# Reordering the last down-projection units of an expert pair, with the activation transposes, hi/lo copies and next-group gather that surround them

A Trainium2 kernel in raw Bass, reviewed for correctness before it was run.

## The reference

~~~python
import jax, jax.numpy as jnp
from jax import lax
import numpy as np
D_MODEL = 1024
BATCH = 1
SEQ = 256
DEPTH = 2
CHUNK = 64
N_MIXERS = 2
LRU_WIDTH = D_MODEL
LRU_BLOCKS = 8
LRU_BLOCK = LRU_WIDTH // LRU_BLOCKS
CONV_WIDTH = 4
LRU_C = 8.0
FOX_HEADS = 16
FOX_HEAD_DIM = D_MODEL // FOX_HEADS
Q_BLOCK = 2 * CHUNK
D_FF = 7 * D_MODEL // 2
N_EXPERTS = 8
TOP_K = 2
RMS_EPS = 1e-6
N_LRU = (DEPTH + 1) // 2
N_FOX = DEPTH // 2
N_DENSE = (DEPTH + 1) // 2
N_MOE = DEPTH // 2
kernel_name = "hybrid_rglru_fox_moe_trunk"
def rms_norm(x, g):
    xf = x.astype(jnp.float32)
    y = xf * lax.rsqrt(jnp.mean(xf * xf, axis=-1, keepdims=True) + RMS_EPS)
    return (y * g.astype(jnp.float32)).astype(x.dtype)
def _lin_combine(c1, c2):
    a1, b1 = c1
    a2, b2 = c2
    return a1 * a2, a2 * b1 + b2
def rg_lru_mixer(h, w_in, conv_w, conv_b, w_a, b_a, w_x, b_x, log_lambda, w_out):
    B, S, _ = h.shape
    proj = h @ w_in
    y_branch, x_branch = jnp.split(proj, 2, axis=-1)
    y_branch = jax.nn.gelu(y_branch)
    xc = lax.conv_general_dilated(
        x_branch, conv_w[:, None, :].astype(x_branch.dtype), window_strides=(1,),
        padding=[(CONV_WIDTH - 1, 0)], dimension_numbers=('NWC', 'WIO', 'NWC'),
        feature_group_count=LRU_WIDTH) + conv_b
    xb = xc.reshape(B, S, LRU_BLOCKS, LRU_BLOCK)
    r = jax.nn.sigmoid(jnp.einsum('bshi,hij->bshj', xb, w_a).reshape(B, S, LRU_WIDTH) + b_a)
    gi = jax.nn.sigmoid(jnp.einsum('bshi,hij->bshj', xb, w_x).reshape(B, S, LRU_WIDTH) + b_x)
    log_a = -LRU_C * r.astype(jnp.float32) * jax.nn.softplus(-log_lambda.astype(jnp.float32))
    a = jnp.exp(log_a)
    mult = jnp.sqrt(-jnp.expm1(2.0 * log_a))
    b = mult * (gi * xc).astype(jnp.float32)
    _, hseq = lax.associative_scan(_lin_combine, (a, b), axis=1)
    return (hseq.astype(h.dtype) * y_branch) @ w_out
def fox_mixer(h, w_in, b_f, q_gain, k_gain, w_out):
    B, S, D = h.shape
    proj = h @ w_in
    q, k, v, g, f = jnp.split(proj, [D, 2 * D, 3 * D, 4 * D], axis=-1)
    q = rms_norm(q.reshape(B, S, FOX_HEADS, FOX_HEAD_DIM), q_gain)
    k = rms_norm(k.reshape(B, S, FOX_HEADS, FOX_HEAD_DIM), k_gain)
    v = v.reshape(B, S, FOX_HEADS, FOX_HEAD_DIM)
    log_f = jax.nn.log_sigmoid(f.astype(jnp.float32) + b_f.astype(jnp.float32))
    F = jnp.cumsum(log_f, axis=1).transpose(0, 2, 1)
    qh = q.transpose(0, 2, 1, 3)
    kh = k.transpose(0, 2, 1, 3)
    vh = v.transpose(0, 2, 1, 3)
    nb = S // Q_BLOCK
    q_blocks = qh.reshape(B, FOX_HEADS, nb, Q_BLOCK, FOX_HEAD_DIM).transpose(2, 0, 1, 3, 4)
    F_blocks = F.reshape(B, FOX_HEADS, nb, Q_BLOCK).transpose(2, 0, 1, 3)
    key_pos = jnp.arange(S)
    scale = FOX_HEAD_DIM ** -0.5
    def attend(args):
        qb, Fq, blk = args
        s = jnp.einsum('bhqd,bhkd->bhqk', qb, kh, preferred_element_type=jnp.float32) * scale
        s = s + Fq[..., None] - F[:, :, None, :]
        q_pos = blk * Q_BLOCK + jnp.arange(Q_BLOCK)
        s = jnp.where(key_pos[None, :] <= q_pos[:, None], s, -jnp.inf)
        p = jax.nn.softmax(s, axis=-1)
        return jnp.einsum('bhqk,bhkd->bhqd', p.astype(vh.dtype), vh)
    o = lax.map(attend, (q_blocks, F_blocks, jnp.arange(nb)))
    o = o.transpose(1, 0, 3, 2, 4).reshape(B, S, D)
    o = o * jax.nn.sigmoid(g)
    return o @ w_out
def swiglu(h, w_gate, w_up, w_down):
    return (jax.nn.silu(h @ w_gate) * (h @ w_up)) @ w_down
def moe_swiglu(h, router, w_gate, w_up, w_down):
    B, S, D = h.shape
    t = h.reshape(B * S, D)
    logits = (t @ router).astype(jnp.float32)
    top_v, top_i = lax.top_k(logits, TOP_K)
    w = jax.nn.softmax(top_v, axis=-1)
    combine = jnp.sum(jax.nn.one_hot(top_i, N_EXPERTS, dtype=jnp.float32) * w[..., None], axis=1)
    out = jnp.zeros_like(t)
    for e in range(N_EXPERTS):
        out = out + combine[:, e:e + 1].astype(t.dtype) * swiglu(t, w_gate[e], w_up[e], w_down[e])
    return out.reshape(B, S, D)
def setup_inputs(seed: int = 0) -> dict:
    key = jax.random.key(seed)
    ks = jax.random.split(key, 24)
    f32 = jnp.float32
    nrm = lambda k, shape, s: jax.random.normal(k, shape, f32) * s
    D = D_MODEL
    u = jax.random.uniform(ks[8], (N_LRU, LRU_WIDTH), f32, minval=0.9, maxval=0.999)
    a0 = u ** (1.0 / LRU_C)
    log_lambda = jnp.log(a0) - jnp.log1p(-a0)
    return {
        "x": nrm(ks[0], (BATCH, SEQ, D), 1.0),
        "norm_mix": 1.0 + nrm(ks[1], (DEPTH, D), 0.01),
        "norm_ffn": 1.0 + nrm(ks[2], (DEPTH, D), 0.01),
        "lru_w_in": nrm(ks[3], (N_LRU, D, 2 * LRU_WIDTH), D ** -0.5),
        "lru_conv_w": nrm(ks[4], (N_LRU, CONV_WIDTH, LRU_WIDTH), CONV_WIDTH ** -0.5),
        "lru_conv_b": nrm(ks[5], (N_LRU, LRU_WIDTH), 0.01),
        "lru_w_a": nrm(ks[6], (N_LRU, LRU_BLOCKS, LRU_BLOCK, LRU_BLOCK), LRU_BLOCK ** -0.5),
        "lru_b_a": nrm(ks[7], (N_LRU, LRU_WIDTH), 0.01),
        "lru_w_x": nrm(ks[9], (N_LRU, LRU_BLOCKS, LRU_BLOCK, LRU_BLOCK), LRU_BLOCK ** -0.5),
        "lru_b_x": nrm(ks[10], (N_LRU, LRU_WIDTH), 0.01),
        "lru_log_lambda": log_lambda,
        "lru_w_out": nrm(ks[11], (N_LRU, LRU_WIDTH, D), LRU_WIDTH ** -0.5),
        "fox_w_in": nrm(ks[12], (N_FOX, D, 4 * D + FOX_HEADS), D ** -0.5),
        "fox_b_f": jax.random.uniform(ks[13], (N_FOX, FOX_HEADS), f32, minval=1.0, maxval=6.0),
        "fox_q_gain": 1.0 + nrm(ks[14], (N_FOX, FOX_HEAD_DIM), 0.01),
        "fox_k_gain": 1.0 + nrm(ks[15], (N_FOX, FOX_HEAD_DIM), 0.01),
        "fox_w_out": nrm(ks[16], (N_FOX, D, D), D ** -0.5),
        "ffn_w_gate": nrm(ks[17], (N_DENSE, D, D_FF), D ** -0.5),
        "ffn_w_up": nrm(ks[18], (N_DENSE, D, D_FF), D ** -0.5),
        "ffn_w_down": nrm(ks[19], (N_DENSE, D_FF, D), D_FF ** -0.5),
        "moe_router": nrm(ks[20], (N_MOE, D, N_EXPERTS), D ** -0.5),
        "moe_w_gate": nrm(ks[21], (N_MOE, N_EXPERTS, D, D_FF), D ** -0.5),
        "moe_w_up": nrm(ks[22], (N_MOE, N_EXPERTS, D, D_FF), D ** -0.5),
        "moe_w_down": nrm(ks[23], (N_MOE, N_EXPERTS, D_FF, D), D_FF ** -0.5),
    }
def reference(x, norm_mix, norm_ffn, lru_w_in, lru_conv_w, lru_conv_b, lru_w_a, lru_b_a,
              lru_w_x, lru_b_x, lru_log_lambda, lru_w_out, fox_w_in, fox_b_f, fox_q_gain,
              fox_k_gain, fox_w_out, ffn_w_gate, ffn_w_up, ffn_w_down, moe_router,
              moe_w_gate, moe_w_up, moe_w_down):
    for i in range(DEPTH):
        j = i // 2
        hn = rms_norm(x, norm_mix[i])
        if i % N_MIXERS == 0:
            x = x + rg_lru_mixer(hn, lru_w_in[j], lru_conv_w[j], lru_conv_b[j], lru_w_a[j],
                                 lru_b_a[j], lru_w_x[j], lru_b_x[j], lru_log_lambda[j], lru_w_out[j])
        else:
            x = x + fox_mixer(hn, fox_w_in[j], fox_b_f[j], fox_q_gain[j], fox_k_gain[j], fox_w_out[j])
        hn = rms_norm(x, norm_ffn[i])
        if i % 2 == 0:
            x = x + swiglu(hn, ffn_w_gate[j], ffn_w_up[j], ffn_w_down[j])
        else:
            x = x + moe_swiglu(hn, moe_router[j], moe_w_gate[j], moe_w_up[j], moe_w_down[j])
    return x
_drawn_inputs = setup_inputs
def setup_inputs(seed=0):
    import zlib
    import numpy as np
    out = dict(_drawn_inputs(seed))
    spreads = {}
    factors = {'lru_b_a': 8.0, 'lru_b_x': 4.031, 'fox_q_gain': 4.012, 'fox_k_gain': 4.042}
    for name, (base, spread) in spreads.items():
        noise = np.random.default_rng([zlib.crc32(name.encode()), seed]).standard_normal(out[name].shape)
        drawn = base * np.exp(spread * noise) if base else spread * noise
        out[name] = __import__('jax').numpy.asarray(drawn.astype(out[name].dtype))
    for name, factor in factors.items():
        out[name] = (out[name] * factor).astype(out[name].dtype)
    return out
~~~

## The kernel before

This version passed the check below.

Parts that the change does not touch are left out, as marked.

~~~python
from contextlib import ExitStack
import concourse.bass as bass
from concourse import mybir
P = 128
D = 1024
KT = D // P
T = 256
TT = T // P
F = 3584
CW = 512
UK = 4
FC = F // CW
H = 16
HD = D // H
E = 8
CONV = 4
LRU_C = 8.0
EPS = 1e-6
NEG = -1e30
BIG = 3e38
HR = 4
LR = 3
RR = 6
FFN_UNITS = FC * 6
N_IN = 8
N_FFN = N_IN + 4
N_FOX = N_FFN + FFN_UNITS
N_FOXOUT = N_FOX + 16
N_MOE = N_FOXOUT + 4
PAIR_UNITS = 2 * FFN_UNITS
RING, SPLIT, RUN = 10, 3, 2
SKIP = 14
TURNS = (PAIR_UNITS + PAIR_UNITS // SKIP) // RING
assert TURNS * RING == PAIR_UNITS + PAIR_UNITS // SKIP and FFN_UNITS % SPLIT == 0
F32 = mybir.dt.float32
F32R = mybir.dt.float32r
I32 = mybir.dt.int32
ALU = mybir.AluOpType
ACT = mybir.ActivationFunctionType
AX_X = mybir.AxisListType.X
def base(c):
    return 0 if c == 0 else 4 + 6 * (c - 1)
def down(c):
    return base(c + 1) + 4 if c < FC - 1 else FFN_UNITS - 2
PAIRS = 4
PAIR_W = [2 * CW, 2 * CW, 2 * CW, CW]
PAIR_U = [w // CW * 2 for w in PAIR_W]
def turns(steps, jobs=(1, 0)):
    for b in range(0, len(steps), RUN):
        for job in jobs:
            for n in steps[b:b + RUN]:
                yield job, n
def pair_table(opening=False):
    units, place = [], {}
    def stage(kind, p, steps, jobs=(1, 0)):
        width = D if kind == "D" else PAIR_W[p]
        tiles = UK * CW // width
        row, col = (p * 2 * UK, 0) if kind == "D" else (0, p * 2 * CW)
        for job, n in turns(steps, jobs):
            place[kind, job, p, n] = len(units)
            units.append((job, "GUD".index(kind), row + n * tiles, col, width))
    for p in range(PAIRS):
        steps = range(PAIR_U[p])
        if p == 0 and opening:
            for kind, job, few in OPENING_STEPS:
                stage(kind, p, few, (job,))
            continue
        stage("G", p, steps)
        if p:
            stage("D", p - 1, range(0, 2))
        stage("U", p, steps)
        if p:
            stage("D", p - 1, range(2, PAIR_U[p - 1]))
    stage("D", PAIRS - 1, range(PAIR_U[PAIRS - 1]), (0, 1))
    assert len(units) == PAIR_UNITS == len(place)
    return units, place
OPENING_STEPS = (("G", 0, range(4)), ("G", 1, range(2)), ("U", 0, range(4)), ("G", 1, range(2, 4)),
                 ("U", 1, range(4)))
TABLE, PLACE = pair_table()
TABLE_0, PLACE_0 = pair_table(True)
HEAVY, HEAVY_0 = ([i for i, unit in enumerate(table) if unit[0] == 0] for table in (TABLE, TABLE_0))
FIRST = 1
def at(count, per, i):
    return count if i is None else i * per + count
PLACES = (2, 3, 4, 5, 9, 7, 0, 1, 8, 6)
def slot(i):
    return PLACES[(i + i // SKIP) % RING]
LANDED = [sum(slot(j) == slot(i) for j in range(i + 1)) for i in range(PAIR_UNITS)]
PER_SLOT = [sum(slot(i) == s for i in range(PAIR_UNITS)) for s in range(RING)]
def last_in_slot(i):
    return max(j for j in range(i - PAIR_UNITS, i) if slot(j % PAIR_UNITS) == slot(i))
class Group:
    def __init__(self, i, ahead=0, opening=False):
        self.i, self.ahead, self.m0 = i, ahead, N_MOE + ahead * PAIR_UNITS
        self.table, self.place, self.heavy = (TABLE_0, PLACE_0, HEAVY_0) if opening else (TABLE, PLACE, HEAVY)
    def units(self, n):
        return at(self.m0 + n, PAIR_UNITS, self.i)
    def nth(self, n, per=1):
        return at(per * self.ahead + n, per, self.i)
    def twice(self, n):
        return at(2 * self.ahead + n, 2, self.i)
    def col(self, later=0):
        return at(2 * (self.ahead + later), 2, self.i)
    def unit(self, kind, job, p, n):
        return self.place[kind, job, p, n % PAIR_U[p]]
    def landed(self, i):
        per = PER_SLOT[slot(i)]
        return at(16 * (LANDED[i] + self.ahead * per), 16 * per, self.i)
    def split(self, n):
        return at(N_MOE + self.ahead * FFN_UNITS + n, FFN_UNITS, self.i)
def freed(group, q):
    return (HEAVY[q - SPLIT] - PAIR_UNITS if q < SPLIT else group.heavy[q - SPLIT]) + 1
def last_dense(place):
    turn, of = (place, RR) if place < RR else (place - RR, LR) if place < RR + LR else (0, HR)
    return max(n for n in range(N_MOE) if n % of == turn)
HEAVY_DONE = PLACE["D", 0, PAIRS - 1, PAIR_U[PAIRS - 1] - 1] + 1
OPENING, SECOND = Group(0, 0, True), Group(0, 1)
AHEAD = [i for i in HEAVY_0 if i < RING]
BOTH = E // 2
LOOPS, LOOPS_MAX = BOTH - 3, E - 3
NC = 2 * E
def hybrid_trunk(nc, x, norm_mix, norm_ffn, lru_w_in, lru_conv_w, lru_conv_b, lru_w_a, lru_b_a, lru_w_x, lru_b_x,
                 lru_log_lambda, lru_w_out, fox_w_in, fox_b_f, fox_q_gain, fox_k_gain, fox_w_out, ffn_w_gate,
                 ffn_w_up, ffn_w_down, moe_router, moe_w_gate, moe_w_up, moe_w_down, out):
    with ExitStack() as ctx:
        def sem(name):
            return ctx.enter_context(nc.semaphore(name))
        def sb(name, shape, dt=F32, where=None):
            return (where or ctx).enter_context(nc.sbuf_tensor(name, shape, dt))
        ps = ctx.enter_context(nc.psum_tensor("ps", [P, 8, CW], F32))
        with ExitStack() as w3:
            ring = sb("ring", [P, RING, UK * CW], where=w3)
        with ExitStack() as w4:
            lows = sb("lows", [P, RING, UK * CW], F32R, where=w4)
        raw = sb("raw", [P, RR, UK * CW])
        wlo = sb("wlo", [P, LR, UK * CW], F32R)
        whi = sb("whi", [P, HR, UK * CW], F32R)
        X = sb("X", [P, TT, D])
        with ExitStack() as r3:
            rows3 = sb("rows3", [P, 3 * D], where=r3)
        with ExitStack() as l3:
            yl_hi, yl_lo = (sb(s, [P, CW], F32R, where=l3) for s in ("yl_hi", "yl_lo"))
            sb("yl_gap", [P, D], where=l3)
            xl = sb("xl", [P, KT, HD], where=l3)
# ... lines 145 to 166 left out
        PAR_CONVW, PAR_CONVB, PAR_BA, PAR_BX, PAR_LAM, PAR_MIX, PAR_FFN = 0, 32, 40, 48, 56, 64, 80
        GAIN = [PAR_MIX, PAR_FFN, PAR_MIX + KT, PAR_FFN + KT]
# ... lines 169 to 198 left out
        with ExitStack() as a3:
# ... lines 200 to 204 left out
            V = sb("V", [P, TT, D], where=a3)
            pT = sb("pT", [P, 2, 4, P], where=a3)
        with ExitStack() as a4:
# ... lines 208 to 217 left out
            S = sb("S", [P, TT, 2 * P], F32R, where=a4)
            ST = sb("ST", [P, 2, T], F32R, where=a4)
# ... lines 220 to 240 left out
        O_BANKS = (4, 5, 6, 7)
        X_BANKS = (1, 4)
        T_BANK0 = (0, 4, 0, 0)
        LEFT, RIGHT = range(UK), range(UK, KT)
        T_BANK = (0, 4)
# ... lines 246 to 271 left out
        m_yhi, m_silu, m_thi, m_ST, m_xh = (sem(s) for s in ("m_yhi", "m_silu", "m_thi", "m_ST", "m_xh"))
        m_ylo, m_acc, m_act, m_tlo, m_S, m_xl, m_col, m_fin = (
            sem(s) for s in ("m_ylo", "m_acc", "m_act", "m_tlo", "m_S", "m_xl", "m_col", "m_fin"))
        m_xs, l_silu, l_act, l_T, l_copied = (sem(s) for s in ("m_xs", "l_silu", "l_act", "l_T", "l_copied"))
        arrived = [sem(f"arrived{i}") for i in range(RING)]
        out_done, sumsq_v, par_in2, ff_T = sem("out_done"), sem("sumsq_v"), sem("par_in2"), sem("ff_T")
# ... lines 278 to 415 left out
        def _(act):
# ... lines 417 to 650 left out
                return ps[:, bank:bank + 4].rearrange("p b n -> p (b n)").rearrange("p (k c) -> p k c", c=2 * P)
            def gathered_hi(group):
                act.wait_ge(m_gat, group.nth(1, 2))
                nc.scalar.activation(xg_hi[:], pair_view()[:, :, 0:P], ACT.Copy)
                nc.scalar.activation(xl[:], pair_view()[:, :, P:P + HD], ACT.Copy).then_inc(m_xh, 1)
            def gathered_lo(group):
                act.wait_ge(m_gat, group.nth(2, 2))
                nc.scalar.activation(xg_lo[:], pair_view(0 if group is OPENING else 4)[:, :, 0:P], ACT.Copy).then_inc(m_xl, 1)
            def y_to_hi(job, done, weighed):
                act.wait_ge(used, done)
                act.wait_ge(m_ST, weighed)
                nc.scalar.activation(y_hi[job], both(0) if job == 0 else ps[:, 2], ACT.Copy,
                                     scale=weight[:, job:job + 1]).then_inc(m_yhi, 1)
            def silu(group, p):
                act.wait_ge(used, group.units(group.unit("G", 0, p, -1) + 1))
                nc.scalar.activation(gt[:, 0:PAIR_W[p]], both(4, PAIR_W[p]), ACT.Silu).then_inc(m_silu, 1)
            def act_T_hi(group, p):
                bank = T_BANK[p > 0]
                act.wait_ge(m_T, group.nth(p + 1, PAIRS))
                nc.scalar.activation(aT_hi[:, p % 2].rearrange("p a s -> p (a s)")[:, 0:PAIR_W[p]],
                                     both(bank, PAIR_W[p]), ACT.Copy).then_inc(m_thi, 1)
            def light_silu(group, p):
                n = PAIR_W[p] // 2
                act.wait_ge(used, group.units(group.unit("G", 1, p, -1) + 1))
                nc.scalar.activation(gl[:, 0:n], ps[:, 6, 0:n], ACT.Silu).then_inc(l_silu, 1)
            def light_T_copy(group, p):
                act.wait_ge(l_T, group.nth(p + 1, PAIRS))
                nc.scalar.activation(light_T(p), light_T_bank(p), ACT.Copy).then_inc(l_copied, 1)
            def selection_T(group):
                act.wait_ge(m_TS, group.nth(1))
                if group is not OPENING:
                    act.wait_ge(m_scat[1], group.nth(0))
                nc.scalar.activation(ST[:].rearrange("p j t -> p (j t)"), ps[:, 0], ACT.Copy)
                nc.scalar.activation(weight[:], ps[:, 1, 0:6:3], ACT.Copy).then_inc(m_ST, 1)
            def gathered(group, following):
                gathered_hi(following)
                hi_to(PAIR_UNITS - 1, group)
                nxt[0] = 0
                hi_to(HEAVY[0], following)
                gathered_lo(following)
            def opening_silus(group):
                unit = group.unit
                hi_to(unit("U", 0, 0, 1), group)
                silu(group, 0)
                hi_to(unit("U", 0, 0, -1), group)
                light_silu(group, 0)
                selection_T(group)
            def pair(group, following):
                unit = group.unit
                if group is OPENING:
                    opening_silus(group)
                else:
                    nxt[0] = 1
                    y_to_hi(0, group.units(HEAVY_DONE - PAIR_UNITS), group.nth(0))
                    hi_to(4, group)
                    y_to_hi(1, group.units(0), group.nth(0))
                    hi_to(5, group)
                for p in range(group is OPENING, PAIRS):
                    if p == 1:
                        hi_to(unit("G", 0, 1, 0) + 2, group)
                        act_T_hi(group, 0)
                        hi_to(unit("G", 0, 1, 0) + 3, group)
                        light_T_copy(group, 0)
                    hi_to(unit("G", 1, p, -1) + 3, group)
                    light_silu(group, p)
                    hi_to(unit("G", 0, p, -1) + 3, group)
                    silu(group, p)
                    if p == 0:
                        hi_to(unit("U", 0, 0, -1) + 3, group)
                        selection_T(group)
                    else:
                        ahead = 3 if p < PAIRS - 1 else 2
                        hi_to(unit("D", 1, p - 1, 3) + ahead, group)
                        light_T_copy(group, p)
                        hi_to(unit("D", 0, p - 1, 2) + ahead, group)
                        act_T_hi(group, p)
                hi_to(unit("D", 0, 2, 3) + 3, group)
                if following is None:
                    hi_to(PAIR_UNITS - 1, group)
                else:
                    gathered(group, following)
            act.wait_ge(w_diff, 1)
            nc.scalar.activation(tv[:, 3], tv[:, 2], ACT.Exp).then_inc(w_exp, 1)
            gathered_hi(OPENING)
            gathered_lo(OPENING)
            pair(OPENING, SECOND)
            pair(SECOND, Group(0, 2))
            act.wait_ge(counted, 1)
            loops = act.value_load(nblk_i[0:1, 0:1], min_val=LOOPS, max_val=LOOPS_MAX)
            with act.Fori(0, loops) as n:
                pair(Group(n, 2), Group(n, 3))
            last = Group(loops, 2)
            pair(last, None)
            y_to_hi(0, last.units(HEAVY_DONE), last.nth(1))
            y_to_hi(1, last.units(PAIR_UNITS), last.nth(1))
        @block.tensor
        def _(pe):
            mm = nc.tensor.matmul
            def tokens_unit(m, b, src, k0, tiles, dst, first, last, steps=range(UK), between=None):
                pe.wait_ge(lo_done, at(m, FFN_UNITS, b))
                for k in steps:
                    for t in range(tiles):
                        hi, lo = src(k0 + k, t)
                        mm(dst(t), hi, whi[:, m % HR, k * CW:(k + 1) * CW], start=first and k == 0, stop=False)
                        mm(dst(t), hi, wlo[:, m % LR, k * CW:(k + 1) * CW], start=False, stop=False)
                        ins = mm(dst(t), lo, whi[:, m % HR, k * CW:(k + 1) * CW], start=False, stop=last and k == UK - 1)
                        if between is not None:
                            between(k * tiles + t)
                    if k == UK - 1:
                        ins.then_inc(used, 1)
            def landed_unit(bank):
                pe.wait_ge(landed[0], 16)
                for c in range(4):
                    dst = ps[:, bank + c // 2, (c % 2) * T:(c % 2 + 1) * T]
                    for k in range(UK):
                        if c == 0:
                            pe.wait_ge(h_f_done, k + 1)
                        ins = mm(dst, raw[:, 0, k * CW + c * P:k * CW + (c + 1) * P], h_f[:, k],
                                 start=k == 0 and c % 2 == 0, stop=False, skip_group_check=True)
                ins.then_inc(used, 1)
            def weights_unit(m, bank, half, columns=range(4)):
                pe.wait_ge(lo_done, m)
                for c in columns:
                    dst = ps[:, bank + c // 2, (c % 2) * T:(c % 2 + 1) * T]
                    for k in range(UK):
                        kk = half * UK + k
                        wh, wl = (w[:, m % n, k * CW + c * P:k * CW + (c + 1) * P] for w, n in ((whi, HR), (wlo, LR)))
                        mm(dst, wh, hT_hi[:, kk], start=half == 0 and k == 0 and c % 2 == 0, stop=False,
                           skip_group_check=True)
                        mm(dst, wh, hT_lo[:, kk], start=False, stop=False, skip_group_check=True)
                        ins = mm(dst, wl, hT_hi[:, kk], start=False, stop=half == 1 and k == UK - 1,
                                 skip_group_check=True)
                if c == 3:
                    ins.then_inc(used, 1)
            def transposes(src, done, banks=(0, 1, 2, 3), k0=0):
                for n, bank in enumerate(banks):
                    for k in range(2):
                        for t in range(TT):
                            ins = nc.tensor.transpose(ps[:, bank, k * T + t * P:k * T + (t + 1) * P],
                                                      src(t, k0 + 2 * n + k), ident[:])
                    ins.then_inc(done, 1)
            def of_xn(t, k):
                return xn[:, t, k * P:(k + 1) * P]
            def stream_transposes(r, half):
                pe.wait_ge(x_done, 2 * r - 1 + half)
                bank = T_BANK0[r] + 2 * half
                transposes(lambda t, k: X[:, t, k * P:(k + 1) * P], xn_T, (bank, bank + 1), UK * half)
            def of_hT(k, t):
# ... lines 799 to 1126 left out
            def act_transposes(group, p):
                bank = T_BANK[p > 0]
                pe.wait_ge(m_act, group.nth(p + 1, PAIRS))
                for a in range(PAIR_W[p] // P):
                    ins = nc.tensor.transpose(ps[:, bank + a // 4, a % 4 * P:(a % 4 + 1) * P],
                                              paired_rows(gt, a), ident[:])
                ins.then_inc(m_T, 1)
            def light_transposes(group, p):
                pe.wait_ge(l_act, group.nth(p + 1, PAIRS))
                for a in range(PAIR_W[p] // P // 2):
                    ins = nc.tensor.transpose(ps[:, 3, a * P:(a + 1) * P], paired_rows(gl, a), ident[:])
# ... lines 1138 to 1163 left out
                ins.then_inc(used, 1)
            def half_unit(group, kind, job, p, n):
                i = group.unit(kind, job, p, n)
                row = group.table[i][2]
                edge = (n == 0, n == PAIR_U[p] - 1)
                if job == 0:
                    heavy_unit(group, i, lambda k: (xg_hi[:, row + k], xg_lo[:, row + k]), 4, *edge)
                else:
                    light_unit(group, i, lambda k: xl[:, row + k], 6 if kind == "G" else 7, *edge)
            def down_unit(group, job, p, n):
                i = group.unit("D", job, p, n)
                edge = (p == 0 and n == 0, p == PAIRS - 1 and n == PAIR_U[p] - 1)
                if job == 0:
                    heavy_unit(group, i, lambda k: (aT_hi[:, p % 2, 2 * n + k], aT_lo[:, p % 2, 2 * n + k]), 0, *edge)
                else:
                    light_unit(group, i, lambda k: aTl[:, p % 2, 2 * n + k], 2, *edge)
            def opening_units(group):
                pe.wait_ge(m_xl, 1)
                for kind, job, few in OPENING_STEPS:
                    if job == 1:
                        pe.wait_ge(m_xs, 1)
                    elif kind == "U":
                        pe.wait_ge(m_silu, 1)
                    for n in few:
                        half_unit(group, kind, job, 0, n)
                        if (kind, job, n) == ("U", 0, 1):
                            pe.wait_ge(m_col, 1)
                            selection_transposes(group)
            def pair(group, following):
                pe.wait_ge(m_xh, group.nth(1))
                if group is OPENING:
                    opening_units(group)
                else:
                    pe.wait_ge(m_xs, group.nth(1))
                for p in range(group is OPENING, PAIRS):
                    for job, n in turns(range(PAIR_U[p])):
                        if p and n == 0 and job == 1:
                            pe.wait_ge(l_silu, group.nth(p, PAIRS))
                        if p == 0 and n == 0 and job == 0:
                            pe.wait_ge(m_xl, group.nth(1))
                        if p and n == 0 and job == 0:
                            pe.wait_ge(*((m_act, group.nth(1, PAIRS)) if p == 1 else (m_tlo, group.nth(p, PAIRS))))
                        if p == 1 and n == 0 and job == 0:
                            pe.wait_ge(m_ST, group.nth(1))
                            act_transposes(group, 0)
                        half_unit(group, "G", job, p, n)
                        if p == 1 and n == 0 and job == 0:
                            if group is not OPENING:
                                pe.wait_ge(m_acc, group.twice(2))
                            light_transposes(group, 0)
                    if p == 0:
                        pe.wait_ge(m_ylo, group.twice(0))
                        pe.wait_ge(m_ST, group.nth(0))
                        scatter(0)
                    else:
                        for job, n in turns(range(0, 2)):
                            if n == 0:
                                pe.wait_ge((m_tlo, l_copied)[job], group.nth(p, PAIRS))
                            down_unit(group, job, p - 1, n)
                    for job, n in turns(range(PAIR_U[p])):
                        if p and n == 0 and job == 1:
                            pe.wait_ge(l_act, group.nth(p, PAIRS))
                        if n == 0 and job == 0:
                            pe.wait_ge(m_silu, group.nth(p + 1, PAIRS))
                        half_unit(group, "U", job, p, n)
                        if p == 0 and n == 1 and job == 0:
                            pe.wait_ge(m_acc, group.twice(1))
                            selection_transposes(group)
                    if p == 0:
                        scatter(1)
                    else:
                        for job, n in turns(range(2, 4)):
                            down_unit(group, job, p - 1, n)
                            if n == 3 and job == 1:
                                light_transposes(group, p)
                            if n == 2 and job == 0:
                                act_transposes(group, p)
                pe.wait_ge(l_copied, group.nth(PAIRS, PAIRS))
                pe.wait_ge(m_tlo, group.nth(PAIRS, PAIRS))
                if following is not None:
                    gather(following, 0)
                for job, n in turns(range(2), (0, 1)):
                    down_unit(group, job, PAIRS - 1, n)
                    if following is not None and job == 0 and n == 0:
                        pe.wait_ge(m_xh, following.nth(1))
                        gather(following, 1)
            pe.wait_ge(hn_hi_done, 2)
            gather(OPENING, 0)
            pe.wait_ge(hn_lo_done, 2)
            gather(OPENING, 1)
            pe.wait_ge(m_xh, 1)
            for n in range(6):
                mm(ps[:, 4 + n % 2, 0:T], ident_r[:], mask_r[:], start=True, stop=True)
            pair(OPENING, SECOND)
            pair(SECOND, Group(0, 2))
            pe.wait_ge(counted, 1)
            loops = pe.value_load(nblk_i[0:1, 0:1], min_val=LOOPS, max_val=LOOPS_MAX)
            with pe.Fori(0, loops) as n:
                pair(Group(n, 2), Group(n, 3))
            last = Group(loops, 2)
            pair(last, None)
            pe.wait_ge(m_ST, last.nth(1))
            for job in range(2):
                pe.wait_ge(m_ylo, last.twice(1 + job))
                for j in range(2):
                    for t in range(TT):
                        ins = scatter_one(4 + 2 * j + t, job, j, t)
                        if job == 1:
                            ins.then_inc(m_scat[j], 1)
        @block.vector
        def _(dve):
            links = [0]
            def mark(ins):
                links[0] += 1
                ins.then_inc(chain, 1)
            def settle():
                dve.wait_ge(chain, links[0])
            def link(ins):
                mark(ins)
                settle()
            nxt = [1]
            def lo_to(n, group=None):
                if group is None:
                    while nxt[0] <= min(n, N_MOE - 1):
                        m = nxt[0]
                        dve.wait_ge(hi_done, m)
                        if m >= LR:
                            dve.wait_ge(used, m - LR + 1)
                        nc.vector.tensor_tensor(wlo[:, m % LR], raw[:, m % RR], whi[:, m % HR].bitcast(F32),
                                                ALU.subtract).then_inc(lo_done, 1)
                        nxt[0] += 1
                    return
                while nxt[0] < FFN_UNITS and group.heavy[nxt[0]] <= n:
                    q, i = nxt[0], group.heavy[nxt[0]]
                    dve.wait_ge(hi_done, group.split(q))
                    nc.vector.tensor_tensor(lows[:, slot(i)], ring[:, slot(i)],
                                            whi[:, 1 + q % SPLIT].bitcast(F32), ALU.subtract).then_inc(lo_done, 1)
                    nxt[0] += 1
            def mean_squares(r):
                nc.vector.tensor_tensor_reduce(xn[:, 1], X[:, 1], X[:, 1], 1.0, 0.0, ALU.mult, ALU.add,
                                               ss[:, 2 * r + 1:2 * r + 2]).then_inc(sumsq_v, 1)
                dve.wait_ge(sumsq, r + 1)
                dve.wait_ge(sumsq_v, r + 1)
                nc.vector.tensor_scalar(ms[:, 2 * r:2 * r + 2], ss[:, 2 * r:2 * r + 2], 1.0 / D, EPS, ALU.mult, ALU.add
                                        ).then_inc(ms_done, 1)
            def stream_mean_squares(r, half):
                dve.wait_ge(sumsq, 4 * r - 1 + 2 * half)
                m = ms[:, 2 * r:2 * r + 2]
                if half == 0:
                    link(nc.vector.tensor_scalar(m, ssh[:, r % 2, 0], 1.0 / D, EPS, ALU.mult, ALU.add))
                else:
                    nc.vector.scalar_tensor_tensor(out=m, in0=ssh[:, r % 2, 1], scalar=1.0 / D, in1=m, op0=ALU.mult,
                                                   op1=ALU.add).then_inc(ms_done, 1)
            def transposed_lo(r, ks=range(KT)):
# ... lines 1318 to 1697 left out
                                               scalar=weight[:, job:job + 1], in1=y_hi[job].bitcast(F32),
                                               op0=ALU.mult, op1=ALU.subtract).then_inc(m_ylo, 1)
            def accumulate(j, group):
                dve.wait_ge(m_scat[j], group.nth(0))
                xj = X[:, :, j * CW:(j + 1) * CW]
                nc.vector.tensor_tensor(xj, ps[:, 2 * j:2 * j + 2], xj, ALU.add).then_inc(m_acc, 1)
            def product(group, p):
                n, bank = PAIR_W[p], 4
                dve.wait_ge(used, group.units(group.unit("U", 0, p, -1) + 1))
                dve.wait_ge(m_silu, group.nth(p + 1, PAIRS))
                nc.vector.tensor_tensor(gt[:, 0:n], gt[:, 0:n], both(bank, n), ALU.mult).then_inc(m_act, 1)
            def act_T_lo(group, p):
                n, bank = PAIR_W[p], T_BANK[p > 0]
                dve.wait_ge(m_thi, group.nth(p + 1, PAIRS))
                nc.vector.tensor_tensor(aT_lo[:, p % 2].rearrange("p a s -> p (a s)")[:, 0:n], both(bank, n),
                                        aT_hi[:, p % 2].rearrange("p a s -> p (a s)")[:, 0:n].bitcast(F32),
                                        ALU.subtract).then_inc(m_tlo, 1)
            def light_product(group, p):
                n = PAIR_W[p] // 2
                dve.wait_ge(used, group.units(group.unit("U", 1, p, -1) + 1))
                dve.wait_ge(l_silu, group.nth(p + 1, PAIRS))
                nc.vector.tensor_tensor(gl[:, 0:n], gl[:, 0:n], ps[:, 7, 0:n], ALU.mult).then_inc(l_act, 1)
            def light_rows(group):
                bank = 0 if group is OPENING else 4
                dve.wait_ge(m_xl, group.nth(1))
                nc.vector.tensor_tensor(xl[:], ps[:, bank:bank + 4].rearrange("p b n -> p (b n)").rearrange(
                    "p (k c) -> p k c", c=2 * P)[:, :, P:P + HD], xl[:], ALU.add).then_inc(m_xs, 1)
            def finished(group, following):
                lo_to(PAIR_UNITS - 1, group)
                nxt[0] = 0
                lo_to(HEAVY[0], following)
                light_rows(following)
            def pair(group, following):
                unit = group.unit
                if group is OPENING:
                    lo_to(unit("U", 0, 0, 1), group)
                    expert_weights()
                    expert_lists()
                    lo_to(unit("U", 0, 0, -1), group)
                    product(group, 0)
                    one_hot(group)
                    light_product(group, 0)
                    lo_to(unit("G", 1, 1, 0) + 2, group)
                    act_T_lo(group, 0)
                else:
                    nxt[0] = 1
                    lo_to(4, group)
                    y_to_lo(0, group.twice(-1))
                    lo_to(5, group)
                    y_to_lo(1, group.twice(0))
                for p in range(group is OPENING, PAIRS):
                    if p == 0:
                        lo_to(unit("G", 0, 0, -1) + 2, group)
                        dve.wait_ge(m_acc, group.twice(0))
                        accumulate(0, group)
                        if following is not None:
                            lo_to(unit("U", 0, 0, 1) + 3, group)
                            one_hot(group)
                        lo_to(unit("U", 1, 0, -1) + 2, group)
                        light_product(group, 0)
                        lo_to(unit("U", 0, 0, -1) + 2, group)
                        product(group, 0)
                        lo_to(unit("U", 0, 0, -1) + 3, group)
                        accumulate(1, group)
                        lo_to(unit("G", 1, 1, 0) + 2, group)
                        act_T_lo(group, 0)
                    else:
                        lo_to(unit("U", 1, p, -1) + 2, group)
                        light_product(group, p)
                        lo_to(unit("U", 0, p, -1) + 2, group)
                        product(group, p)
                        lo_to(unit("D", 1, p - 1, 3) + 2, group)
                        act_T_lo(group, p)
                if following is None:
                    lo_to(PAIR_UNITS - 1, group)
                else:
                    finished(group, following)
            nxt[0] = 0
            lo_to(OPENING.heavy[0], OPENING)
            light_rows(OPENING)
            pair(OPENING, SECOND)
            pair(SECOND, Group(0, 2))
            dve.wait_ge(counted, 1)
            loops = dve.value_load(nblk_i[0:1, 0:1], min_val=LOOPS, max_val=LOOPS_MAX)
            with dve.Fori(0, loops) as n:
                pair(Group(n, 2), Group(n, 3))
            last = Group(loops, 2)
            pair(last, None)
            for job in range(2):
                y_to_lo(job, last.twice(1 + job))
            for j in range(2):
                for t in range(TT):
                    dve.wait_ge(m_scat[j], last.nth(1 + t))
                    xj = X[:, t, j * CW:(j + 1) * CW]
                    nc.vector.tensor_tensor(xj, ps[:, 4 + 2 * j + t], xj, ALU.add).then_inc(m_fin, 1)
_INS = ['x', 'norm_mix', 'norm_ffn', 'lru_w_in', 'lru_conv_w', 'lru_conv_b', 'lru_w_a', 'lru_b_a', 'lru_w_x',
        'lru_b_x', 'lru_log_lambda', 'lru_w_out', 'fox_w_in', 'fox_b_f', 'fox_q_gain', 'fox_k_gain', 'fox_w_out',
        'ffn_w_gate', 'ffn_w_up', 'ffn_w_down', 'moe_router', 'moe_w_gate', 'moe_w_up', 'moe_w_down']
_OUTS = [((1, T, D), 'float32')]
def kernel(**inputs):
    import numpy as _np
    import concourse.bacc as _bacc
    from concourse import mybir as _mybir
    from concourse.bass_utils import run_bass_kernel_spmd as _run
    nc = _bacc.Bacc("TRN2", target_bir_lowering=False, num_devices=1)
    arrays, args = {}, []
    for name in _INS:
        a = _np.ascontiguousarray(inputs[name])
        arrays[f"in_{name}_dram"] = a
        args.append(nc.dram_tensor(f"in_{name}_dram", a.shape, _mybir.dt.from_np(a.dtype), kind="ExternalInput").ap())
    for i, (shape, dtype) in enumerate(_OUTS):
        dt = _mybir.dt.from_np(_np.dtype(dtype))
        args.append(nc.dram_tensor(f"out_{i}_dram", shape, dt, kind="ExternalOutput").ap())
    hybrid_trunk(nc, *args)
    r = _run(nc, [arrays], core_ids=[0])
    return r.results[0]["out_0_dram"]
~~~

## The change

At the end of each expert pair, the last two down-projection steps of pair 2 now run heavy first and light second. The heavy activation transposes of pair 3 are therefore issued earlier, and the light units cover their evacuation. TensorE's waits for the transposed activations move from before the next group's gather to the first down unit that reads each operand, so the gather also hides copy latency. ScalarE and VectorE follow the same order, and the unit table feeding the weight ring is built from the same `LAST_DOWN` list.

~~~diff
--- before.py
+++ after.py
@@ -44,8 +44,9 @@
     return base(c + 1) + 4 if c < FC - 1 else FFN_UNITS - 2
 PAIRS = 4
 PAIR_W = [2 * CW, 2 * CW, 2 * CW, CW]
 PAIR_U = [w // CW * 2 for w in PAIR_W]
+LAST_DOWN = [(1, 0), (1, 0), (1, 0), (0, 1)]
 def turns(steps, jobs=(1, 0)):
     for b in range(0, len(steps), RUN):
         for job in jobs:
             for n in steps[b:b + RUN]:
@@ -69,9 +70,9 @@
         if p:
             stage("D", p - 1, range(0, 2))
         stage("U", p, steps)
         if p:
-            stage("D", p - 1, range(2, PAIR_U[p - 1]))
+            stage("D", p - 1, range(2, PAIR_U[p - 1]), LAST_DOWN[p])
     stage("D", PAIRS - 1, range(PAIR_U[PAIRS - 1]), (0, 1))
     assert len(units) == PAIR_UNITS == len(place)
     return units, place
 OPENING_STEPS = (("G", 0, range(4)), ("G", 1, range(2)), ("U", 0, range(4)), ("G", 1, range(2, 4)),
@@ -718,14 +719,18 @@
                     if p == 0:
                         hi_to(unit("U", 0, 0, -1) + 3, group)
                         selection_T(group)
                     else:
-                        ahead = 3 if p < PAIRS - 1 else 2
-                        hi_to(unit("D", 1, p - 1, 3) + ahead, group)
+                        if p == PAIRS - 1:
+                            break
+                        hi_to(unit("D", 1, p - 1, 3) + 3, group)
                         light_T_copy(group, p)
-                        hi_to(unit("D", 0, p - 1, 2) + ahead, group)
+                        hi_to(unit("D", 0, p - 1, 2) + 3, group)
                         act_T_hi(group, p)
-                hi_to(unit("D", 0, 2, 3) + 3, group)
+                hi_to(unit("D", 0, 2, 3), group)
+                act_T_hi(group, PAIRS - 1)
+                hi_to(unit("D", 0, 3, 0), group)
+                light_T_copy(group, PAIRS - 1)
                 if following is None:
                     hi_to(PAIR_UNITS - 1, group)
                 else:
                     gathered(group, following)
@@ -1231,19 +1236,19 @@
                             selection_transposes(group)
                     if p == 0:
                         scatter(1)
                     else:
-                        for job, n in turns(range(2, 4)):
+                        for job, n in turns(range(2, 4), LAST_DOWN[p]):
                             down_unit(group, job, p - 1, n)
                             if n == 3 and job == 1:
                                 light_transposes(group, p)
                             if n == 2 and job == 0:
                                 act_transposes(group, p)
-                pe.wait_ge(l_copied, group.nth(PAIRS, PAIRS))
-                pe.wait_ge(m_tlo, group.nth(PAIRS, PAIRS))
                 if following is not None:
                     gather(following, 0)
                 for job, n in turns(range(2), (0, 1)):
+                    if n == 0:
+                        pe.wait_ge((m_tlo, l_copied)[job], group.nth(PAIRS, PAIRS))
                     down_unit(group, job, PAIRS - 1, n)
                     if following is not None and job == 0 and n == 0:
                         pe.wait_ge(m_xh, following.nth(1))
                         gather(following, 1)
@@ -1765,9 +1770,9 @@
                         lo_to(unit("U", 1, p, -1) + 2, group)
                         light_product(group, p)
                         lo_to(unit("U", 0, p, -1) + 2, group)
                         product(group, p)
-                        lo_to(unit("D", 1, p - 1, 3) + 2, group)
+                        lo_to(unit("D", 1, p - 1, 3) + 2 if p < PAIRS - 1 else unit("D", 0, 2, 3), group)
                         act_T_lo(group, p)
                 if following is None:
                     lo_to(PAIR_UNITS - 1, group)
                 else:
~~~

## The check

The check is the build for the chip, then a run in the instruction-level simulator with its race detector on. The run must end, and the outputs must be finite and agree with the reference within bounds. The ways it can end:

A. it passes
B. a data race: two accesses to the same memory (SBUF, PSUM or DRAM) that nothing orders, a PSUM bank conflict among them
C. a semaphore race: a wait that different increments can meet, or an increment or clear that is not ordered with a wait and can change what the wait sees
D. deadlock or hang: instructions wait on each other for ever, whether the build finds the cycle, the simulator stops, or the run times out
E. NaN or inf turns up in an output or on the way
F. wrong values: finite, but they differ from the reference by more than the check allows
G. a read of memory that was never written or still holds another tile's data, or an access out of bounds
H. the build refuses the kernel: no space, an operand or instruction that the hardware rules do not allow, or a check of the builder such as low-precision accumulation
I. the chip stops the program with an error

## The review, before the run

**Order of units.** The table has 84 units. Units 76..79 were D1 2, D1 3, D0 2, D0 3. They are now D0 2, D0 3, D1 2, D1 3, and D3 stays at 80..83. Both `stage("D", p - 1, range(2, PAIR_U[p - 1]), LAST_DOWN[p])` and TensorE's `turns(range(2, 4), LAST_DOWN[p])` use the same list, so `used` still counts in table order. Both tables change alike. `HEAVY_DONE` stays 82, and `freed` follows the new tail 76, 77, 80, 81.

**Progress.**
- ScalarE's hi for 77 needs `used` at 75, for 80 at 76, and for 81 at 77. None depends on later work.
- VectorE splits 76 and 77 before `product(3)`, so the later `lo_to(77)` does nothing.
- TensorE runs 76, transposes after `m_act`, then runs 77 to 79, `light_transposes`, the gather and 80.
- ScalarE runs hi 77, `act_T_hi(3)`, hi 80, `light_T_copy(3)`, `gathered_hi`, then hi 81. TensorE needs hi 81 only after gather 0. No cycle found.

**Ring and SBUF.** Slot 80 was last held by unit 70, slot 78 by 68 and slot 79 by 69. `aT_hi[:, 1]` was last read by units of p=1, which finish before the `m_T` increment. `gt` and `gl` are rewritten only after their transposes. `xg_hi` and `xl` are rewritten after `m_gat`, which follows the last gate and up units.

**PSUM banks 0 to 3.** Units 76 and 77 accumulate in banks 0 and 1, and units 78 and 79 in bank 2. `light_transposes(3)` writes bank 3 after the `l_copied` wait at D2 n=0. These are safe.

**PSUM banks 4 to 7, the least trusted place.** `act_transposes(group, 3)` writes bank 4, since `T_BANK[p > 0]` is 4 and the width is 512. ScalarE reads that bank in `act_T_hi(3)`, and VectorE reads it in `act_T_lo(3)`, which increments `m_tlo`. `gather(following, 0)` then fills banks 4 to 7. `pair_view` spans four banks, and `light_rows` and `gathered_lo` use bank 4 for every group but the opening one. The `m_xh` wait before gather 1 shows that the hi part sits in the same banks.

Before the change, `pe.wait_ge(m_tlo, group.nth(PAIRS, PAIRS))` stood ahead of the gather. It protected the D3 operand and also the reuse of bank 4. The new `pe.wait_ge((m_tlo, l_copied)[job], ...)` stands after `gather(following, 0)`.

The other waits on TensorE do not replace it:
- Unit 77 waits for its `lo_done`. VectorE does that subtract before `product(3)`, hence before `act_T_lo(3)`, and hi 77 precedes `act_T_hi(3)` on ScalarE.
- `m_act` at 4 and `l_act` at 4 come from the products, which precede `act_T_lo(3)`.
- Units 78 and 79 wait for ring loads, whose slots were freed by units 68 and 69.
- The one-hot selection for the next group is made at p=0.
- `lo_done` for unit 80 would imply `act_T_lo(3)`, but unit 80 comes after the gather.

So the gather's matmuls into bank 4 have no visible order against the two reads of the transposed activations. Units 77 to 79 probably give the copies enough time, so values may come out right. Elapsed time is not a happens-before edge, though. The Trainium skill's PSUM page says the chip does not arbitrate such same-bank accesses and asks for a semaphore guard by bank and quadrant. The fault would first appear at the end of the opening group.

Dropping the early `l_copied` wait is harmless. It guards bank 3 and `aTl`, and the gather touches neither.

The remaining doubt is the body of `gather`, which is not shown. A wait inside it on `m_tlo` would close the hole, but the old outer wait would then have been redundant.

**Numerics.** Start and stop edges, operand splits and accumulation groups are unchanged. Only independent heavy and light units swap places.

A 17%, B 72%, C 2%, D 4%, E 1%, F 2%, G 1%, H 1%, I 0%.

Forecast: B.

## The result

The version failed with a data race.

~~~text
PsumBankConflict: PSUM bank conflict (core 0): PE WRITE(ps) and the earlier Activation READ(ps) both use PSUM bank 4, partitions 0-31, and nothing orders them: the earlier instruction is Activation instruction #322 and engine PE is only synchronized with Activation instructions through #321. Two engines may not access one 2048-byte PSUM bank within the same 32-partition quadrant at the same time, reads included and whether or not their bytes overlap (here partitions 0-127 on Activation and 0-127 on PE): the bank is one single-ported RAM per partition and the hardware does not arbitrate. On trn2 the NEFF runs to completion and NRT reports TRAINIUM_NC_ERROR_TYPE_PSUM_COLLISION (NRT_EXEC_COMPLETED_WITH_ERR, code 1004), a colliding read can return corrupted data and a colliding Activation or DVE write is mostly dropped; measured for every pairing of a PE write, an Activation read or write and a DVE read or write in one block, clean across quadrants and across banks. Order the two with a semaphore wait, or put them on different banks. (neuron-cc's scheduler fences such pairs, in a pass concourse does not run; Tile serializes the accesses to each PSUM bank.)
Prior Instruction I-2847 : ACT Activation wait:S[m_T]>=4 out=[dt.float32r@aT_hi_set+1024:[[2048, 128], [1, 512]]] in=[dt.float32@ps_set+2048:[[4096, 128], [1, 512]], 0, 1, 0] func=ActivationFunctionType.Copy  update:S[m_thi]++1
Current Instruction I-7148 :  PE Matmult wait:S[m_S]>=2 out=[dt.float32@ps_set+2048:[[4096, 128], [1, 256]]] in=[dt.float32r@S_set:[[512, 128], [1, 256]], dt.float32r@hn_hi_set:[[2048, 128], [1, 128]]] start_tensor_calc=True stop_tensor_calc=False tile_size=(128, 128) tile_position=(0, 0) 
~~~

## The repair

A later version passed the same check. Against the failing version:

~~~diff
--- before.py
+++ after.py
@@ -1237,23 +1237,24 @@
                     if p == 0:
                         scatter(1)
                     else:
                         for job, n in turns(range(2, 4), LAST_DOWN[p]):
                             down_unit(group, job, p - 1, n)
                             if n == 3 and job == 1:
                                 light_transposes(group, p)
                             if n == 2 and job == 0:
                                 act_transposes(group, p)
+                pe.wait_ge(m_tlo, group.nth(PAIRS, PAIRS))
                 if following is not None:
                     gather(following, 0)
                 for job, n in turns(range(2), (0, 1)):
-                    if n == 0:
-                        pe.wait_ge((m_tlo, l_copied)[job], group.nth(PAIRS, PAIRS))
+                    if n == 0 and job == 1:
+                        pe.wait_ge(l_copied, group.nth(PAIRS, PAIRS))
                     down_unit(group, job, PAIRS - 1, n)
                     if following is not None and job == 0 and n == 0:
                         pe.wait_ge(m_xh, following.nth(1))
                         gather(following, 1)
             pe.wait_ge(hn_hi_done, 2)
             gather(OPENING, 0)
             pe.wait_ge(hn_lo_done, 2)
             gather(OPENING, 1)
             pe.wait_ge(m_xh, 1)
~~~

## Which parts matter

Each of these was run through the same check:

- only the part of the repair at lines 1246 to 1246 (from `if following is not None:`) of the failing version: passed the check
- only the part of the repair at lines 1249 to 1250 (from `if n == 0:`) of the failing version: failed with a data race, as before

## Why

The fault is a moved wait. Before the change, TensorE ran `pe.wait_ge(m_tlo, group.nth(PAIRS, PAIRS))` ahead of `gather(following, 0)`. Afterwards the same wait stands after the gather, as `pe.wait_ge((m_tlo, l_copied)[job], group.nth(PAIRS, PAIRS))` in front of the down units that read the operand.

The old wait did two jobs. It made the D3 operand `aT_lo` ready, and it also released PSUM bank 4. The move kept the first and lost the second.

The order of events at the end of a pair is as follows.

1. After down unit D0 2, `act_transposes(group, 3)` writes bank 4, because `T_BANK[p > 0]` is 4 and the width is 512.
2. ScalarE runs the hi split for unit 77, then `act_T_hi(group, PAIRS - 1)`, which reads bank 4 and increments `m_thi`.
3. VectorE waits for `m_thi`, reads bank 4 again in `act_T_lo` and increments `m_tlo`.
4. TensorE runs units 77 to 79 and `light_transposes`, then `gather(following, 0)`, which writes bank 4.

Nothing TensorE waits for before the gather in step 4 implies that step 2 or step 3 has finished. `m_act` and `l_act` come from products that VectorE issues before `act_T_lo`. The split for unit 77 precedes `act_T_hi` on ScalarE. The first heavy unit whose split follows `act_T_lo` on VectorE is unit 80, and it comes after the gather.

The message fits this. The earlier instruction waits `m_T>=4` and reads `ps_set+2048`, which is 4 banks of 512 floats, so bank 4. It writes `aT_hi_set+1024`, the second half, and increments `m_thi`. A target of 4 is `nth(4, PAIRS)` with `ahead` 0, so this is `act_T_hi` for the opening group at p = 3. The later instruction is a TensorE matmul that waits `m_S>=2`, multiplies `S_set` with `hn_hi_set` and writes the same bank, which fits the gather for the second group. "Only synchronized with Activation instructions through #321" means TensorE knows of everything just short of that read, #322. That #321 is the hi split of unit 77 is an inference from code order.

In the repair, the inserted `pe.wait_ge(m_tlo, group.nth(PAIRS, PAIRS))` ahead of the gather removes the fault, and that part alone passed. It is a real cure. `act_T_lo` waits for `m_thi` before it reads, so `m_tlo` at its target means that both the ScalarE and the VectorE read of bank 4 are done. One wait covers both readers.

The other part narrows the late wait to the light job's `l_copied`. It is tidying: it drops a wait on `m_tlo` that the first part has made redundant. Alone it failed with a data race as before.

The later position of the `l_copied` wait did no harm. The passing version keeps it after the gather, and the light transposes use bank 3. The swap of the heavy and light units also stays in the passing version, so it is not at fault by itself.

The evidence does not settle whether the checker would also have objected to the VectorE read, since only the first conflict is printed. The body of `gather` is not shown. That it fills banks 4 to 7 rests on `pair_view`, `gathered_lo` and `light_rows`; the message confirms bank 4.

## On a chip

It is a real hazard: the Trainium skill's PSUM page says that two engines on one bank and quadrant at once are not arbitrated, raise an error status and can return wrong data to the reader, and a gather that ran early would also overwrite the transposed activations. Whether the two would overlap in time, with three down units and the light transposes between them, is not shown by any run.

## The review in hindsight

The forecast was right, and the named place is the one in the message: `act_T_hi` at p = 3 against the gather in bank 4, first at the end of the opening group.

The deciding step was to ask what the old `m_tlo` wait protected besides the operand named beside it, and then to test each remaining TensorE wait to see whether it implied that the readers had finished. Stating that unit 80's split would have implied it, but comes after the gather, closed the last escape among the waits shown; the unseen body of `gather` was rightly left as a doubt.

There is one real slip. The ring paragraph says slot 78 was last held by 68 and slot 79 by 69, and the list of TensorE waits repeats it. By `PLACES[(i + i // SKIP) % RING]`, unit 78 has index 83 % 10 = 3, last used by unit 69 (73). Unit 79 has index 84 % 10 = 4, last used by unit 60 (64), since 74 is skipped. The conclusion stands, because both units are long before `act_T_lo(3)`.

The remark that units 77 to 79 probably give the copies enough time is a guess about timing that no run supports.

## What to carry to other kernels

Before a wait is moved later to its first consumer, list everything it ordered, including the reuse of the PSUM bank from which the awaited result is copied. If another write to that bank lies between the old and the new position, that wait, or another that cannot be met before the reads have finished, must stay ahead of that write. A wait on the last engine in a chain of readers can cover them all, as `m_tlo` does here because `act_T_lo` itself waits for `m_thi`. Intervening work on the writing engine is not an order unless one of its waits cannot be met before the read has finished.
